# A change to a kernel

A Trainium2 kernel in raw Bass. Each change is traced through the code before it is run; then its result is given, and at the end why.

## The inputs

From the reference program:

~~~python
D_MODEL = 2048
BATCH = 1
SEQ = 256
DEPTH = 2
HEAD_DIM = 128
ATTN_WIDTH = D_MODEL // 2
N_HEADS_A = ATTN_WIDTH // HEAD_DIM
IDX_HEADS = 16
IDX_DIM = 64
INDEX_TOPK = 256
Q_BLOCK = 128
REL_BUCKETS = 32
REL_MAX_DIST = 128
CONV_CH = D_MODEL // 2
CONV_WIDTH = 31
POOL_WINDOWS = (2, 4, 8, 16)
POOL_GROUPS = len(POOL_WINDOWS)
POOL_CH = D_MODEL // POOL_GROUPS
N_GROUPS = 4
EXPERTS_PER_GROUP = 4
N_EXPERTS = N_GROUPS * EXPERTS_PER_GROUP
EXPERT_FF = D_MODEL // 4
INNER_TOPK = 2
IN_SPLITS = (ATTN_WIDTH, HEAD_DIM, HEAD_DIM, IDX_HEADS * IDX_DIM, IDX_DIM, IDX_HEADS, 2 * CONV_CH)
IN_WIDTH = sum(IN_SPLITS)
MIX_WIDTH = ATTN_WIDTH + CONV_CH
N_EVEN = (DEPTH + 1) // 2
N_ODD = DEPTH // 2
NORM_EPS = 1e-6
kernel_name = "dsa_conformer_pool_hmoe_hybrid"
_drawn_inputs = setup_inputs
def setup_inputs(seed: int = 0) -> dict:
    key = jax.random.key(seed)
    ks = jax.random.split(key, 24)
    def nrm(k, shape, scale):
        return jax.random.normal(k, shape, jnp.float32) * scale
    def gain(k, shape):
        return 1.0 + 0.05 * jax.random.normal(k, shape, jnp.float32)
    return {
        "x": nrm(ks[0], (BATCH, SEQ, D_MODEL), 1.0),
        "rel_bias": nrm(ks[1], (REL_BUCKETS, N_HEADS_A), 0.5),
        "mix_norm_e": gain(ks[2], (N_EVEN, D_MODEL)),
        "w_in_e": nrm(ks[3], (N_EVEN, D_MODEL, IN_WIDTH), D_MODEL ** -0.5),
        "q_norm_e": gain(ks[4], (N_EVEN, HEAD_DIM)),
        "k_norm_e": gain(ks[5], (N_EVEN, HEAD_DIM)),
        "conv_w_e": nrm(ks[6], (N_EVEN, CONV_WIDTH, CONV_CH), CONV_WIDTH ** -0.5),
        "conv_b_e": nrm(ks[7], (N_EVEN, CONV_CH), 0.02),
        "conv_ln_g_e": gain(ks[8], (N_EVEN, CONV_CH)),
        "conv_ln_b_e": nrm(ks[9], (N_EVEN, CONV_CH), 0.02),
        "w_out_e": nrm(ks[10], (N_EVEN, MIX_WIDTH, D_MODEL), MIX_WIDTH ** -0.5),
        "mix_norm_o": gain(ks[11], (N_ODD, D_MODEL)),
        "pool_w_o": nrm(ks[12], (N_ODD, POOL_GROUPS, POOL_CH, POOL_CH), POOL_CH ** -0.5),
        "pool_scale_o": gain(ks[13], (N_ODD, D_MODEL)),
        "ffn_norm": gain(ks[14], (DEPTH, D_MODEL)),
        "router_group_w": nrm(ks[15], (DEPTH, D_MODEL, N_GROUPS), D_MODEL ** -0.5),
        "router_group_b": nrm(ks[16], (DEPTH, N_GROUPS), 0.01),
        "router_expert_w": nrm(ks[17], (DEPTH, D_MODEL, N_EXPERTS), D_MODEL ** -0.5),
        "router_expert_b": nrm(ks[18], (DEPTH, N_EXPERTS), 0.01),
        "w_gate": nrm(ks[19], (DEPTH, N_EXPERTS, D_MODEL, EXPERT_FF), D_MODEL ** -0.5),
        "w_up": nrm(ks[20], (DEPTH, N_EXPERTS, D_MODEL, EXPERT_FF), D_MODEL ** -0.5),
        "w_down": nrm(ks[21], (DEPTH, N_EXPERTS, EXPERT_FF, D_MODEL), EXPERT_FF ** -0.5),
    }
def setup_inputs(seed=0):
    import zlib
    import numpy as np
    out = dict(_drawn_inputs(seed))
    spreads = {}
    factors = {'q_norm_e': 2.822,
     'k_norm_e': 2.755,
     'conv_ln_b_e': 3.107,
     'router_group_b': 3.613,
     'router_expert_b': 4.706}
    for name, (base, spread) in spreads.items():
        noise = np.random.default_rng([zlib.crc32(name.encode()), seed]).standard_normal(out[name].shape)
        drawn = base * np.exp(spread * noise) if base else spread * noise
        out[name] = __import__('jax').numpy.asarray(drawn.astype(out[name].dtype))
    for name, factor in factors.items():
        out[name] = (out[name] * factor).astype(out[name].dtype)
    return out
~~~

## The kernel

This version passes the check below. Parts that the changes do not touch are left out, as marked.

~~~python
from contextlib import ExitStack
import numpy as np
import concourse.bass as bass
from concourse import mybir
ALU = mybir.AluOpType
ACT = mybir.ActivationFunctionType
F32 = mybir.dt.float32
I32 = mybir.dt.int32
F32R = mybir.dt.float32r
X = mybir.AxisListType.X
P = 128
D = 2048
SEQ = 256
NT = SEQ // P
KC = D // P
# ... lines 16 to 20 left out
CC = CCH // P
PAD = TAPS - 1
WINDOWS = (2, 4, 8, 16)
NG, EPG = 4, 4
NE = NG * EPG
FF = 512
FC = FF // P
# ... lines 28 to 36 left out
KVW = 256
IKW = 80
RING = 8
BLK = 4 * 512
HALF = BLK // 2
# ... lines 42 to 51 stand in the diff
V_ROWS = 3 * CC + 2
CW_ROWS = TAPS * CC
CW_HALF = CW_ROWS // 2
# ... lines 55 to 66 left out
JOBS = mixer0_jobs()
JOB_AT = {name: i for i, (name, _) in enumerate(JOBS)}
BANKS = dict(JOBS)
# ... lines 70 to 75 left out
def owner_before(name, bank):
    before = [n for n, banks in JOBS[:JOB_AT[name]] if bank in banks]
# ... lines 78 to 83 left out
def build(nc, a):
    x_in, out = a["x"], a["out"]
    ctx = ExitStack()
    with ctx:
        def sb(name, shape, dt=F32):
            return ctx.enter_context(nc.sbuf_tensor(name, shape, dt))
        def sem(name):
            return ctx.enter_context(nc.semaphore(name))
        x_sb = sb("x_sb", [P, NT, D])
        xn = sb("xn", [P, NT * D])
        split_hi = sb("split_hi", [P, SPLITS, HALF], F32R)
# ... lines 95 to 101 stand in the diff
        router_b = sb("router_b", [P, 20])
        ones = sb("ones", [P, P])
        sumsq = sb("sumsq", [P, 4, NT])
        part_sq = sb("part_sq", [P, 4, NT, 4])
        meansq = sb("meansq", [P, 4, NT])
# ... lines 107 to 118 stand in the diff
        def cut(at, *shape):
            n = int(np.prod(shape))
            assert at + n <= WORK, (at, n)
            flat = work[:, at:at + n]
            if len(shape) == 2:
                flat = flat.rearrange("p (a b) -> p a b", b=shape[1])
            if len(shape) == 3:
                flat = flat.rearrange("p (a b c) -> p a b c", b=shape[1], c=shape[2])
            return flat, at + n
        STAGES = 3
        GAIN_AT = CC * (PAD + SEQ) + CC * SEQ
# ... lines 130 to 164 left out
        def cat_cut(at, a, b):
            return [cat[:, at + i * a * b:at + (i + 1) * a * b].rearrange("p (a b) -> p a b", b=b) for i in range(2)]
        hT = cat_cut(0, KC, SEQ)
        convT = cat_cut(0, CC, SEQ)
# ... lines 169 to 186 stand in the diff
        oneh, o3 = cut(o3, NT, NG)
        sel1, o3 = cut(o3, NT, NG)
        sel2, o3 = cut(o3, NT, NG)
        t4a, o3 = cut(o3, NT, NG)
        t4b, o3 = cut(o3, NT, NG)
        el, o3 = cut(o3, NT, EPG)
        ex_g, o3 = cut(o3, NT, NG)
        ex_e, o3 = cut(o3, NT, EPG)
        wgt, o3 = cut(o3, NT, EPG)
        prod, o3 = cut(o3, NT, NE)
        comb, o3 = cut(o3, NT, NPASS * EPG)
        rank_in, o3 = cut(o3, NT, NPASS)
# ... lines 199 to 210 stand in the diff
        CONV_TAPS = CC * TAPS
        router_in = sem("router_in")
# ... lines 213 to 282 left out
        moe = []
        for l in range(2):
            moe.append({n: sem(f"{n}_{l}") for n in (
# ... lines 286 to 292 stand in the diff
        def in_block(kq, col, n):
            return lambda slot: [(ring[:, slot, 0:4 * n].rearrange("p (k n) -> p k n", k=4),
                                  w_in[:, 4 * kq:4 * kq + 4, col:col + n])]
        def kvi_block(kq):
            def parts(slot):
                out = []
                for h in range(2):
                    rows = slice(4 * kq + 2 * h, 4 * kq + 2 * h + 2)
                    both = ring[:, slot, h * HALF:h * HALF + 2 * (KVW + IKW)].rearrange("p (k n) -> p k n", k=2)
# ... lines 302 to 309 left out
        for col in (GA0, GG0, K0, IQ0, IQ0 + 512, GA0 + 512, GG0 + 512, Q0, Q0 + 512):
            mixer_blocks += [kvi_block(kq) if col == K0 else in_block(kq, col, 512) for kq in range(4)]
        DIRECT0 = len(mixer_blocks)
        for half in (0, 2):
# ... lines 314 to 328 left out
        def raw_half(slot, half, n=HALF):
# ... lines 330 to 335 left out
        def unit_done(eng, l, p, e, kind):
            eng.wait_ge(moe[l]["used"], p * (2 * PASS_BLOCKS) + (8 * (UNITS.index((e, kind)) + 1) + SPLITS))
# ... lines 338 to 366 left out
        def _(sp):
# ... lines 368 to 393 left out
            def stream_round(l, base):
                split = moe[l]["lo"]
# ... lines 396 to 407 left out
            for l in range(2):
                for j in range(RING):
# ... lines 410 to 412 left out
                    elif owner < POOL0:
                        sp.wait_ge(moe[0]["lo"], splits_more + 2 * (owner - MOE0[0] + 1))
# ... lines 415 to 418 left out
                sp.wait_ge(moe[l]["route_done"], 1)
                more = sp.value_load(npass_i[0:1, 2 * l + 1:2 * l + 2], min_val=0, max_val=NG)
                with sp.If(more > 0):
                    for j in range(RING):
                        sp.wait_ge(moe[l]["lo"], 2 * (ROUND + j - RING + 1))
                        load_moe(l, 0, j)
                    stream_round(l, ROUND)
                if l == 0:
                    splits_more = more * (2 * PASS_BLOCKS)
                    for g in range(NG):
                        sp.wait_ge(moe[0]["lo"], splits_more + 2 * (ROUND - RING + g + 1))
# ... lines 430 to 432 left out
                else:
                    for i in range(8):
                        t, b = i // 4, i % 4
                        sp.wait_ge(moe[1]["x_moved"], more * 8 + (8 * (NG - 1) + i + 2))
                        cols = slice(b * 512, (b + 1) * 512)
                        sp.dma_start(out[0, t * P:(t + 1) * P, cols], x_sb[:, t, cols]).then_inc(x_stored, 16)
            sp.wait_ge(x_stored, 16 * 8)
        @block.gpsimd
        def _(pool):
# ... lines 442 to 448 left out
            def head_root(n, dst, tmp, src, width):
                nc.gpsimd.tensor_scalar(tmp, src, 1.0 / HD, EPS, ALU.mult, ALU.add).then_inc(head_ms, 1)
                pool.wait_ge(head_ms, n + 1)
                nc.gpsimd.tensor_tensor(dst, tmp, minus_half[:, 0:width], ALU.pow).then_inc(head_rs, 1)
# ... lines 453 to 456 left out
            for i in range(2):
                for t in range(NT):
                    pool.wait_ge(hsq_done, NT * i + t + 1)
                    heads = slice(4 * i, 4 * i + 4)
# ... lines 461 to 481 stand in the diff
                return nc.scalar.activation(out, in_, ACT.Copy, scale=scale)
            act.dma_start(const_sb[:], a["const"]).then_inc(ident_in, 16)
# ... lines 484 to 494 left out
            at = [0]
            def split_to(end):
                for u in range(at[0], end):
# ... lines 498 to 502 left out
                    copy(split_hi[:, u % SPLITS, 0:n], raw_half(b % RING, u % 2, n)).then_inc(mixer_hi, 1)
# ... lines 504 to 523 left out
            copy(cw_sb[:], ps[:, 2, 64:64 + CW_ROWS], 0.5).then_inc(vec_out, 1)
            act.wait_ge(vec_done, 2)
            copy(bias_row, ps[0:HEADS, 3, :]).then_inc(vec_out, 1)
# ... lines 527 to 600 left out
            for i in range(6):
                wait_job(f"pT{i}")
                dst = pT0[:, i * 512:(i + 1) * 512] if i < 2 else pT1[:, (i - 2) // 2, (i % 2) * 512:(i % 2) * 512 + 512]
                copy(dst, ps[:, BANKS[f"pT{i}"][0], :]).then_inc(pT_out, 1)
# ... lines 605 to 609 left out
            for h in range(2):
                act.wait_ge(ln_step, 2 + h)
                half = slice(4 * h, 4 * h + 4)
                nc.scalar.activation(vsq[:, half, :], conv[:, half, :], ACT.Square).then_inc(squared, 1)
            split_past("q1", 4)
            def hi_of_conv(j):
                act.wait_ge(conv_done, j + 1)
                copy(convT[0][:, 2 * j:2 * j + 2, :], conv[:, 2 * j:2 * j + 2, :]).then_inc(conv_hi, 1)
# ... lines 618 to 631 left out
            def moe_act(l):
# ... lines 633 to 644 left out
                def split(p, first, last):
                    for u in range(first, last):
                        if u % 2 == 0:
                            act.wait_ge(m["in"][moe_slot(l, u // 2)],
                                        p * (16 * PASS_BLOCKS // RING) + 16 * (u // 2 // RING + 1))
                        act.wait_ge(m["used"], p * (2 * PASS_BLOCKS) + (u + 1))
                        copy(split_hi[:, u % SPLITS, :], raw_half(moe_slot(l, u // 2), u % 2)).then_inc(m["hi"], 1)
                split(0, 0, 4)
                act.wait_ge(m["exp_in"], 1)
# ... lines 654 to 665 stand in the diff
                    act.dma_start(band, a["band"]).then_inc(band_in, 16)
                    load_router(act, 1)
                def y_hi():
# ... lines 669 to 677 stand in the diff
                            .then_inc(m["th_gate_done"], 1)
                    if not first_pass:
                        split(p, 0, 4)
# ... lines 681 to 694 stand in the diff
                    copy(pickT[:], ps[:, BANK_T, 0:NT * P].rearrange("p (t s) -> p t s", t=NT))
                    copy(comb_slot, ps[:, BANK_T, NT * P:NT * P + EPG]).then_inc(m["misc_out"], 1)
                    for e in range(1, EPG):
                        gate = 8 * UNITS.index((e, "g"))
                        split(p, 19 if e == 1 else gate - 4, gate + 10)
                        turned(e - 1)
                        split(p, gate + 10, gate + 12)
# ... lines 702 to 713 stand in the diff
                one_pass(0, True)
                with act.Fori(1, n) as p:
# ... lines 716 to 724 left out
            for u in range(2 * NG):
                if u == SPLITS:
                    for i in range(8):
                        act.wait_ge(dT_done, i + 1)
                        copy(dT[0][:, 2 * i:2 * i + 2, :], ps[:, i, :].rearrange("p (c s) -> p c s", c=2)).then_inc(pooled_hi, 1)
# ... lines 730 to 733 left out
                copy(split_hi[:, u % SPLITS, :], raw_half((POOL0 + u // 2) % RING, u % 2)).then_inc(pool_hi, 1)
            moe_act(1)
        @block.vector
        def _(dve):
            tt = nc.vector.tensor_tensor
            ts = nc.vector.tensor_scalar
            stt = nc.vector.scalar_tensor_tensor
            nc.vector.memset(minus_half[:], -0.5)
            nc.vector.memset(ones[:], 1.0).then_inc(set_up, 1)
# ... lines 743 to 746 left out
            def norm(i, permuted):
                dve.wait_ge(sq_done, 8 * (i + 1))
                nc.vector.tensor_reduce(sumsq[:, i, :], part_sq[:, i], X, ALU.add).then_inc(sum_done, 1)
# ... lines 750 to 754 left out
                for n in range(4):
                    t, h = (n // 2, n % 2) if permuted else (n % 2, n // 2)
# ... lines 757 to 763 stand in the diff
                        dst, src, by = dst[:, half], src[:, half], by[:, half]
                    stt(out=dst, in0=src, scalar=rstd[:, i, t:t + 1], in1=by, op0=ALU.mult, op1=ALU.mult).then_inc(xn_done, 1)
            def low(dst, full, hi):
                return tt(dst, full, hi.bitcast(F32), ALU.subtract)
            def split_channels():
                for q in range(8):
                    t, kq = q // 4, q % 4
                    at = (slice(None), slice(4 * kq, 4 * kq + 4), slice(t * P, (t + 1) * P))
                    dve.wait_ge(normed_hi, q + 1)
                    low(hT[1][at], ps[:, q, :].rearrange("p (k s) -> p k s", k=4), hT[0][at]).then_inc(xT_out, 1)
# ... lines 774 to 784 left out
            at = [0, 0]
            taps_open = [0]
            def convolve(more):
                end = min(at[1] + more, taps_open[0])
                for n in range(at[1], end):
# ... lines 790 to 794 left out
                    else:
                        dve.wait_ge(conv_step, n - 1)
                        stt(out=conv[:, c, :], in0=uT[:, c, w:w + SEQ], scalar=tap, in1=conv[:, c, :],
                            op0=ALU.mult, op1=ALU.add).then_inc(conv_step, 1)
# ... lines 799 to 895 left out
            for t, (flat, lg) in enumerate(((flat0, logits0), (flat1, bias_sb))):
                wait_job(f"lg{t}")
                first, end = BANKS[f"lg{t}"][0], BANKS[f"lg{t}"][-1] + 1
# ... lines 899 to 909 left out
            def add_x(n, t, bank):
                cols = x_sb[:, t, n * 512:(n + 1) * 512]
# ... lines 912 to 923 left out
            for h in range(2):
                half = conv[:, 4 * h:4 * h + 4, :]
# ... lines 926 to 933 left out
            def scale_conv(j):
                if j == 0:
                    wait_job("rstd")
                two = conv[:, 2 * j:2 * j + 2, :]
                tt(two, two, ps[:, BANKS["rstd"][0], 0:SEQ].unsqueeze(1).to_broadcast([P, 2, SEQ]), ALU.mult).then_inc(ln_step, 1)
            def silu(j):
                dve.wait_ge(th_conv_done, j + 1)
                two = conv[:, 2 * j:2 * j + 2, :]
                stt(out=two, in0=th_conv[:, 2 * j:2 * j + 2, :], scalar=1.0, in1=two, op0=ALU.add, op1=ALU.mult) \
                    .then_inc(conv_done, 1)
            def lo_of_conv(j):
                dve.wait_ge(conv_hi, j + 1)
                two = slice(2 * j, 2 * j + 2)
# ... lines 947 to 964 left out
            def moe_dve(l):
# ... lines 966 to 970 left out
                def split(p, first, last):
                    for u in range(first, last):
                        dve.wait_ge(m["hi"], p * (2 * PASS_BLOCKS) + (u + 1))
                        low(split_lo[:, u % SPLITS, :], raw_half(moe_slot(l, u // 2), u % 2), split_hi[:, u % SPLITS, :]) \
                            .then_inc(m["lo"], 1)
                split(0, 0, 4)
                steps = [0]
                def chain(ins):
                    steps[0] += 1
                    ins.then_inc(m["route_step"], 1)
                    dve.wait_ge(m["route_step"], steps[0])
# ... lines 982 to 987 left out
                col = lambda i: stat[:, i, :].unsqueeze(2)
# ... lines 989 to 994 left out
                chain(tt(oneh, glog, col(0).to_broadcast([P, NT, NG]), ALU.subtract))
                tick_off().then_inc(m["exp_in"], 1)
                dve.wait_ge(m["exp_out"], 1)
# ... lines 998 to 1017 stand in the diff
                chain(tt(el, el, col(3).to_broadcast([P, NT, EPG]), ALU.subtract))
                tick_off().then_inc(m["exp_in"], 1)
                chain(tt(sel1, sel1, sel2, ALU.add))
# ... lines 1021 to 1024 left out
                chain(tt(col(6), col(6), col(2), ALU.mult))
                chain(tt(wgt, wgt, col(6).to_broadcast([P, NT, EPG]), ALU.mult))
                chain(ts(wgt, wgt, 0.5, None, ALU.mult))
# ... lines 1028 to 1034 stand in the diff
                chain(nc.vector.tensor_copy(npass_i[:, 2 * l + 1:2 * l + 2], cnt[:, 1:2]))
                chain(ts(cnt[:, 2:3], cnt[:, 1:2], float(NG), None, ALU.add))
                chain(nc.vector.tensor_copy(npass_i[:, 2 * l:2 * l + 1], cnt[:, 2:3]))
                nc.vector.tensor_copy(comb_now, comb[:, :, 0:EPG])
                tick_off().then_inc(m["x_moved"], 1)
                tick_off().then_inc(m["route_done"], 1)
# ... lines 1041 to 1053 stand in the diff
                    low(y[1][:, cols], ps[:, BANK_Y + b, :], y[0][:, cols]).then_inc(m["y_lo"], 1)
                def add_y(p, i):
                    t, b = i // 4, i % 4
# ... lines 1057 to 1065 stand in the diff
                            op0=ALU.add, op1=ALU.mult).then_inc(m["gated_done"], 1)
                    def times_up(e):
                        dve.wait_ge(m["gated_done"], p * EPG + (e + 1))
                        dve.wait_ge(m["misc_out"], p + 1)
                        unit_done(dve, l, p, e, "u")
                        by_j = lambda t: t.rearrange("p (j k) -> p j k", k=FC)
                        stt(out=act.rearrange("p (k j) -> p j k", k=FC), in0=by_j(gated[:, e % 2, :]),
                            scalar=comb_slot[:, e:e + 1], in1=by_j(ps[:, 2, :]), op0=ALU.mult, op1=ALU.mult) \
# ... lines 1074 to 1089 stand in the diff
                        split(p, at + 4, at + 10)
                        turned_lo(e - 1)
                        split(p, at + 10, at + 12)
                        if e == 1:
                            dve.wait_ge(m["misc_done"], p + 1)
                            pick_tokens(p + 1)
                        split(p, at + 12, at + 13)
                        gate(e)
# ... lines 1098 to 1111 stand in the diff
                with dve.Fori(1, n) as p:
                    one_pass(p)
                for b in range(4):
                    y_lo(more + (NG - 1), b)
                dve.wait_ge(m["x_moved"], more * 8 + (8 * (NG - 1) + 1))
# ... lines 1117 to 1131 left out
            for i in range(8):
# ... lines 1133 to 1138 left out
                tt(mixed[:, i % 2, :], ps[:, i, :], scale_bc[:, g * 512:(g + 1) * 512], ALU.mult).then_inc(mix_step, 1)
                dve.wait_ge(mix_step, 2 * i + 1)
                cols = x_sb[:, t, g * 512:(g + 1) * 512]
                tt(cols, mixed[:, i % 2, :], cols, ALU.add).then_inc(mix_step, 1)
            moe_dve(1)
        @block.tensor
        def _(pe):
            mm = nc.tensor.matmul
            def turn(dst, src, n=P):
                return nc.tensor.transpose(dst, src, ident[0:n, 0:n])
            pe.wait_ge(ident_in, 16)
            pe.wait_ge(set_up, 1)
            def turn_vectors():
# ... lines 1152 to 1156 left out
                mm(ps[0:HEADS, 3, :], rel_sb, one_hot, start=True, stop=True).then_inc(vec_done, 1)
            def turn_x(i, n):
                for q in range(8):
                    t, kq = q // 4, q % 4
# ... lines 1161 to 1167 stand in the diff
                for b in BANKS[name]:
                    if (owner := owner_before(name, b)) is not None:
                        signal, count = emptied(owner)
                        pe.wait_ge(signal, count)
            def product(out, stationary, moving, start, stop, **how):
                (sh, sl), (mh, ml) = stationary, moving
                mm(out, sh, mh, start=start, stop=False, **how)
                mm(out, sh, ml, start=False, stop=False, **how)
                return mm(out, sl, mh, start=False, stop=stop, **how)
            def pick_parts(parts, *index):
                return [part[index] for part in parts]
            ALL = slice(None)
# ... lines 1180 to 1187 left out
            def channels_job(name, between=lambda q: None):
                start_job(name)
                for q in range(8):
                    between(q)
                    w = next_unit(2, 512)
                    for k in range(2):
                        first, end = q == 0 and k == 0, q == 7 and k == 1
# ... lines 1195 to 1373 left out
            def moe_pe(l):
                m = moe[l]
                pe.sem_inc(m["used"], SPLITS)
                turn_x(1 if l == 0 else 3, 1 + l)
                pe.wait_ge(router_in, 16 * 4 * (l + 1))
                for t in range(NT):
                    for k in range(KC):
                        last = mm(ps[:, 2, 32 * t:32 * t + 20], hT32[:, k, t * P:(t + 1) * P], router_w[:, k, :],
# ... lines 1382 to 1413 stand in the diff
                    last.then_inc(m["scattered"], 1)
                def one_pass(p, first_pass=False):
                    unit_no = [0]
                    def weights(k, n):
                        u = unit_no[0]
# ... lines 1419 to 1427 stand in the diff
                            last.then_inc(m["used"], 1)
                            between(q)
                    def turn_act(e):
                        pe.wait_ge(m["act_done"], p * EPG + (e + 1))
                        if e == 0:
                            pe.wait_ge(m["misc_out"], p + 1)
# ... lines 1434 to 1470 stand in the diff
                n = pe.value_load(npass_i[0:1, 2 * l:2 * l + 1], min_val=NG, max_val=2 * NG)
                one_pass(0, True)
# ... lines 1473 to 1479 stand in the diff
                if c % 8 == 0:
                    pe.wait_ge(xn_done, 4 * 2 + 2 * (c // 8) + 2)
                bank, off, g = c // 2, (c % 2) * SEQ, c // 4
# ... lines 1483 to 1498 left out
                    last.then_inc(mix_done, 1)
            moe_pe(1)
# ... lines 1501 to 1507 stand in the diff
    const = np.concatenate([np.eye(P, dtype=np.float32), before, slots, causal, prio, np.eye(P, dtype=np.float32)[::-1]], axis=1)
    dist = np.maximum(255 - np.arange(512), 0)
# ... lines 1510 to 1533 left out
~~~

## The check

Each version is built for the chip and then run in the instruction-level simulator with its race detector on. The run must end, and the outputs must be finite and agree with the reference within bounds. A version can fail by a data race, a semaphore race, a deadlock, NaN or inf, wrong values, a read of memory that it has not written, or a refusal by the build. The simulator fills memory that was never written with NaN and refuses most reads of bytes that still belong to an earlier tile.

## Change 1, to the kernel above

~~~diff
--- before.py
+++ after.py
@@ -42,10 +42,10 @@
 SPLITS = 4
 ROUND = NG * EPG * 12
 PASS_BLOCKS = EPG * 12
-UNITS = [(0, "g"), (0, "u"), (1, "g"), (0, "d"), (1, "u"), (2, "g"), (1, "d"), (2, "u"), (3, "g"), (2, "d"),
-         (3, "u"), (3, "d")]
+UNITS = [(0, "g"), (0, "u"), (1, "g"), (0, "d"), (1, "u"), (2, "g"), (1, "d"), (2, "u"), (3, "g"), (3, "u"),
+         (2, "d"), (3, "d")]
 BANK_U, BANK_T, BANK_Y = 2, 3, 4
-GATHER_BANK = (0, 1, 0, 1)
+GATHER_BANK = (0, 1, 4, 5, 6, 7, 0, 1)
 SCATTER_AT = (1, 3, 5, 7, 9, 11, 13, 14)
 NPASS = 2 * NG + 1
 V_CB, V_LG, V_LB, V_QN, V_KN = 0, CC, 2 * CC, 3 * CC, 3 * CC + 1
@@ -95,7 +95,7 @@
         split_lo = sb("split_lo", [P, SPLITS, HALF], F32R)
         cat = sb("cat", [P, 4 * D], F32R)
         ring = sb("ring", [P, RING, BLK])
-        const_sb = sb("const_sb", [P, 4 * P + SEQ + 8])
+        const_sb = sb("const_sb", [P, 5 * P + SEQ + 8])
         vec_sb = sb("vec_sb", [P, V_ROWS])
         cw_sb = sb("cw_sb", [P, CW_ROWS])
         router_w = sb("router_w", [P, KC, 20])
@@ -107,12 +107,13 @@
         rstd = sb("rstd", [P, 4, NT])
         minus_half = sb("minus_half", [P, 8])
         tick = sb("tick", [P, 24])
-        upside = const_sb[:, 3 * P + SEQ + 8:]
         ident = const_sb[:, 0:P]
         before = const_sb[:, P:2 * P]
-        slot_no = const_sb[:, 2 * P:3 * P]
-        causal = const_sb[:, 3 * P:3 * P + SEQ]
-        prio = const_sb[:, 3 * P + SEQ:3 * P + SEQ + 4]
+        slot_no = const_sb[:, 2 * P:4 * P]
+        causal = const_sb[:, 4 * P:4 * P + SEQ]
+        prio = const_sb[:, 4 * P + SEQ:4 * P + SEQ + 4]
+        upside = const_sb[:, 4 * P + SEQ + 8:]
+        sorted_x = xn[:].rearrange("p (k s) -> p k s", k=KC)
         pickT = sb("pickT", [P, NT, P], F32R)
         WORK = 9968
         work = sb("work", [P, WORK])
@@ -169,18 +170,17 @@
         attnT = xn[:, NT * HEADS * HD:].rearrange("p (h s) -> p h s", h=HEADS)
         dT = cat_cut(0, KC, SEQ)
         hgT = cat_cut(0, KC, P)
-        actT = cat_cut(2 * D, FC, P)
+        actT = [cat_cut(2 * D + i * 2 * FF, FC, P) for i in range(2)]
         y = [cat[:, (2 + i) * D:(3 + i) * D] for i in range(2)]
         scale_bc = gain
         next_gain, o2 = cut(0, D)
         mixed, o2 = cut(o2, 2, 512)
         band, _ = cut(GAIN_AT + D + STAGES * 512, NT, 4 * SEQ)
         hT32, _ = cut(0, KC, SEQ)
-        stage, end = cut(GAIN_AT + D, STAGES, 512)
         th_gate, o3 = cut(0, 2, 512)
         gated, o3 = cut(o3, 2, 512)
         act, o3 = cut(o3, 512)
-        pick, o3 = cut(o3, NT, P)
+        pick, o3 = cut(o3, NT, 2 * P)
         comb_now, o3 = cut(o3, NT, EPG)
         comb_slot, o3 = cut(o3, EPG)
         lgt, o3 = cut(o3, NT, 20)
@@ -199,12 +199,16 @@
         gmax, o3 = cut(o3, NT, 1)
         stat, o3 = cut(o3, 8, NT)
         cnt, o3 = cut(o3, NG)
+        lower, o3 = cut(o3, NT, NG)
+        late, o3 = cut(o3, NT, 1)
+        window, o3 = cut(o3, NPASS)
         assert o3 <= GAIN_AT
         vec_rows = conv.rearrange("p a b -> p (a b)")[:, 0:3 * P].rearrange("p (a b) -> p a b", a=3)
         one_hot = conv.rearrange("p a b -> p (a b)")[0:BUCKETS, 512:1024]
         rel_sb = conv.rearrange("p a b -> p (a b)")[0:BUCKETS, 1024:1024 + HEADS]
         bias_row = conv.rearrange("p a b -> p (a b)")[0:HEADS, 1536:2048]
         npass_i = sb("npass_i", [P, 4], I32)
+        window_i = sb("window_i", [P, 2 * NPASS], I32)
         ps = ctx.enter_context(nc.psum_tensor("ps", [P, 8, 512], F32))
         bias_dram = nc.dram_tensor("bias_dram", [HEADS, 512], F32, kind="Internal").ap()
         CHUNK_PAIRS = ((0, 1), (2, 3), (4, 5), (6, 7))
@@ -286,7 +290,7 @@
                 "router_done", "route_step", "exp_out", "exp_in", "rank_done", "route_done", "pick_ready", "gathered", "gather_out",
                 "rank_in", "misc_done", "misc_out", "th_gate_done", "gated_done", "act_done",
                 "actT_done", "actT_out", "slots_hi",
-                "actT_hi", "staged", "y_hi", "y_lo", "scattered", "x_moved", "hi", "lo", "used")})
+                "actT_hi", "sorted_out", "y_hi", "y_lo", "scattered", "x_moved", "hi", "lo", "used")})
             moe[l]["in"] = [sem(f"moe_in{l}_{s}") for s in range(RING)]
         w_in = a["w_in_e"][0].rearrange("(p k) n -> p k n", k=KC)
         w_out = a["w_out_e"][0].rearrange("(c p) n -> p c n", p=P)
@@ -461,21 +465,9 @@
                     head_root(1 + NT * i + t, hrs[:, t, heads], hms[:, t, heads], hsq[:, t, heads], 4)
             pool.wait_ge(ln_step, 4)
             nc.gpsimd.tensor_tensor(rstd_conv, rvar, minus_half[:, 0:NT], ALU.pow).then_inc(ln_pool, 1)
-            def add_passes(l):
-                m = moe[l]
-                pool.wait_ge(m["route_done"], 1)
-                n = pool.value_load(npass_i[0:1, 2 * l:2 * l + 1], min_val=NG, max_val=2 * NG)
-                with pool.Fori(1, n) as p:
-                    for i in range(8):
-                        t, b = i // 4, i % 4
-                        pool.wait_ge(m["staged"], (p - 1) * 8 + (i + 1))
-                        cols = x_sb[:, t, b * 512:(b + 1) * 512]
-                        nc.gpsimd.tensor_tensor(cols, stage[:, i % STAGES, :], cols, ALU.add).then_inc(m["x_moved"], 1)
             root(1)
-            add_passes(0)
             root(2)
             root(3)
-            add_passes(1)
         @block.scalar
         def _(act):
             def copy(out, in_, scale=1.0):
@@ -654,12 +646,16 @@
                 nc.scalar.activation(ex_g, oneh, ACT.Exp).then_inc(m["exp_out"], 1)
                 act.wait_ge(m["exp_in"], 2)
                 nc.scalar.activation(ex_e, el, ACT.Exp).then_inc(m["exp_out"], 1)
-                def slots_hi(p, q):
-                    act.wait_ge(m["gathered"], p * 4 + (q + 1))
-                    copy(hgT[0][:, 4 * q:4 * q + 4, :], ps[:, GATHER_BANK[q], :].rearrange("p (k s) -> p k s", k=4)) \
-                        .then_inc(m["slots_hi"], 1)
-                for q in range(4):
-                    slots_hi(0, q)
+                def slots_hi(p, q, w):
+                    if q == 0:
+                        unit_done(act, l, p - 1, EPG - 1, "u")
+                    copy(hgT[0][:, 4 * q:4 * q + 4, :], sorted_x[:, 4 * q:4 * q + 4, bass.ds(w, P)]).then_inc(m["slots_hi"], 1)
+                for i in range(8):
+                    act.wait_ge(m["gathered"], i + 1)
+                    two = slice(2 * i, 2 * i + 2)
+                    both = ps[:, GATHER_BANK[i], :].rearrange("p (k s) -> p k s", k=2)
+                    copy(hgT[0][:, two, :], both[:, :, 0:P]).then_inc(m["slots_hi"], 1)
+                    copy(sorted_x[:, two, :], both).then_inc(m["sorted_out"], 1)
                 act.wait_ge(m["route_done"], 1)
                 if l == 0:
                     load_gain(2, a["mix_norm_o"])
@@ -669,9 +665,10 @@
                     for b in range(4):
                         copy(y[0][:, b * 512:(b + 1) * 512], ps[:, BANK_Y + b, :]).then_inc(m["y_hi"], 1)
                 def one_pass(p, first_pass=False):
+                    w = act.value_load(window_i[0:1, bass.ds(p + (l * NPASS + 1), 1)], min_val=0, max_val=P)
                     def turned(e):
                         act.wait_ge(m["actT_done"], p * EPG + (e + 1))
-                        copy(actT[0], ps[:, BANK_T, :].rearrange("p (k s) -> p k s", k=FC)).then_inc(m["actT_hi"], 1)
+                        copy(actT[e % 2][0], ps[:, BANK_T, :].rearrange("p (k s) -> p k s", k=FC)).then_inc(m["actT_hi"], 1)
                     def tanh(e):
                         unit_done(act, l, p, e, "g")
                         nc.scalar.activation(th_gate[:, e % 2, :], ps[:, e % 2, :], ACT.Tanh, scale=0.5) \
@@ -681,14 +678,6 @@
                         y_hi()
                     for u in range(4, 19):
                         split(p, u, u + 1)
-                        if not first_pass and u - 3 in SCATTER_AT:
-                            i = SCATTER_AT.index(u - 3)
-                            act.wait_ge(m["scattered"], (p - 1) * 8 + (i + 1))
-                            if i == 0:
-                                act.wait_ge(m["x_moved"], (p - 1) * 8 + 1)
-                            if i >= STAGES:
-                                act.wait_ge(m["x_moved"], (p - 1) * 8 + (i - STAGES + 2))
-                            copy(stage[:, i % STAGES, :], ps[:, BANK_Y + i % 4, :]).then_inc(m["staged"], 1)
                         if u == 10:
                             tanh(0)
                     act.wait_ge(m["misc_done"], p + 1)
@@ -702,12 +691,16 @@
                         tanh(e)
                         if e < EPG - 1:
                             split(p, gate + 12, gate + 20)
-                    split(p, gate + 12, 92)
-                    for q in range(3):
-                        slots_hi(p + 1, q)
+                    split(p, gate + 12, 84)
+                    slots_hi(p + 1, 0, w)
+                    split(p, 84, 88)
                     turned(EPG - 1)
+                    split(p, 88, 90)
+                    slots_hi(p + 1, 1, w)
+                    split(p, 90, 92)
+                    slots_hi(p + 1, 2, w)
                     split(p, 92, 94)
-                    slots_hi(p + 1, 3)
+                    slots_hi(p + 1, 3, w)
                     split(p, 94, 96)
                 more = act.value_load(npass_i[0:1, 2 * l + 1:2 * l + 2], min_val=0, max_val=NG)
                 n = act.value_load(npass_i[0:1, 2 * l:2 * l + 1], min_val=NG, max_val=2 * NG)
@@ -757,7 +750,7 @@
                     dst, src, by = xn[:, t * D:(t + 1) * D], x_sb[:, t, :], next_gain if i == 3 else gain
                     if permuted:
                         half = slice(8 * h, 8 * h + 8)
-                        dst = dst.rearrange("p (k j) -> p k j", k=KC)[:, half, :]
+                        dst = sorted_x[:, half, t * P:(t + 1) * P]
                         src, by = [z.rearrange("p (j k) -> p k j", k=KC)[:, half, :] for z in (src, by)]
                     else:
                         half = slice(h * D // 2, (h + 1) * D // 2)
@@ -998,20 +991,29 @@
                 chain(nc.vector.tensor_reduce(col(1), ex_g, X, ALU.add))
                 chain(nc.vector.reciprocal(col(2), col(1)))
                 first_max(oneh, glog, col(0))
+                chain(tt(lower, prio.unsqueeze(1).to_broadcast([P, NT, NG]), gmax.to_broadcast([P, NT, NG]), ALU.is_lt))
                 tick_off().then_inc(m["rank_in"], 1)
                 p4 = prod.rearrange("p t (g e) -> p t g e", g=NG)
                 chain(tt(p4, lgt[:, :, NG:20].rearrange("p t (g e) -> p t g e", g=NG),
                          oneh.unsqueeze(3).to_broadcast([P, NT, NG, EPG]), ALU.mult))
                 chain(nc.vector.tensor_reduce(el, prod.rearrange("p t (g e) -> p t e g", g=NG), X, ALU.add))
                 dve.wait_ge(m["rank_done"], 1)
-                rank = ps[:, BANK_T, 0:16].rearrange("p (t c) -> p t c", t=NT)[:, :, 0:NG]
-                chain(stt(out=rank_in[:, :, 0:NG], in0=rank, scalar=1.0, in1=oneh, op0=ALU.add, op1=ALU.mult))
-                chain(ts(rank_in[:, :, NG:2 * NG], rank_in[:, :, 0:NG], -1.0 - P, None, ALU.add))
-                chain(ts(rank_in[:, :, 0:NG], rank_in[:, :, 0:NG], -1.0, None, ALU.add))
+                place = ps[:, BANK_T, 0:16].rearrange("p (t c) -> p t c", t=NT)[:, :, 0:NG]
+                chain(tt(t4b, place, oneh, ALU.mult))
+                chain(nc.vector.tensor_reduce(col(7), t4b, X, ALU.add))
+                for t in range(NT):
+                    last = ts(pick[:, t, :], slot_no, stat[:, 7, t:t + 1], None, ALU.is_equal)
+                last.then_inc(m["pick_ready"], 1)
+                rank = ps[:, BANK_T, 32:48].rearrange("p (t c) -> p t c", t=NT)[:, :, 0:NG]
+                chain(stt(out=t4a, in0=rank, scalar=float(P), in1=oneh, op0=ALU.is_ge, op1=ALU.mult))
+                chain(nc.vector.tensor_reduce(late, t4a, X, ALU.max))
+                nc.vector.memset(window[:, NG:], float(P))
+                chain(ts(window[:, 0:NG], ps[:, BANK_T, 24:24 + NG], float(P), None, ALU.min))
+                for t in range(NT):
+                    ts(rank_in[:, t, 0:NG], window[:, 0:NG], -1.0, stat[:, 7, t:t + 1], ALU.mult, ALU.add)
+                ts(rank_in[:, :, NG:2 * NG], col(7).to_broadcast([P, NT, NG]), -float(P), None, ALU.add)
                 nc.vector.memset(rank_in[:, :, 2 * NG:], -1.0)
-                for t in range(NT):
-                    last = ts(pick[:, t, :], slot_no, rank_in[:, t, 0:1], None, ALU.is_equal)
-                last.then_inc(m["pick_ready"], 1)
+                chain(nc.vector.tensor_copy(window_i[:, l * NPASS:(l + 1) * NPASS], window))
                 first_max(sel1, el, col(3))
                 chain(stt(out=t4b, in0=sel1, scalar=NEG, in1=el, op0=ALU.mult, op1=ALU.add))
                 first_max(sel2, t4b, col(4))
@@ -1028,7 +1030,8 @@
                 c4 = comb[:, :, 0:NE].rearrange("p t (g e) -> p t g e", g=NG)
                 chain(tt(c4, wgt.unsqueeze(2).to_broadcast([P, NT, NG, EPG]),
                          oneh.unsqueeze(3).to_broadcast([P, NT, NG, EPG]), ALU.mult))
-                nc.vector.tensor_copy(comb[:, :, NE:2 * NE], comb[:, :, 0:NE])
+                chain(tt(comb[:, :, NE:2 * NE], comb[:, :, 0:NE], late.to_broadcast([P, NT, NE]), ALU.mult))
+                chain(tt(comb[:, :, 0:NE], comb[:, :, 0:NE], comb[:, :, NE:2 * NE], ALU.subtract))
                 nc.vector.memset(comb[:, :, 2 * NE:], 0.0)
                 chain(nc.vector.tensor_reduce(cnt[:, 0:1], ps[:, BANK_T, 16:16 + NG], X, ALU.max))
                 chain(ts(cnt[:, 1:2], cnt[:, 0:1], float(P), float(NG), ALU.is_gt, ALU.mult))
@@ -1041,13 +1044,12 @@
                 def pick_tokens(p):
                     nc.vector.tensor_copy(comb_now, comb[:, :, bass.ds(p * EPG, EPG)])
                     for t in range(NT):
-                        last = ts(pick[:, t, :], slot_no, rank_in[:, t, bass.ds(p, 1)], None, ALU.is_equal)
+                        last = ts(pick[:, t, 0:P], slot_no[:, 0:P], rank_in[:, t, bass.ds(p, 1)], None, ALU.is_equal)
                     last.then_inc(m["pick_ready"], 1)
-                def slots_lo(p, q):
-                    dve.wait_ge(m["slots_hi"], p * 4 + (q + 1))
+                def slots_lo(p, q, w):
+                    dve.wait_ge(m["slots_hi"], p * 4 + (q + 5))
                     part = (slice(None), slice(4 * q, 4 * q + 4))
-                    low(hgT[1][part], ps[:, GATHER_BANK[q], :].rearrange("p (k s) -> p k s", k=4), hgT[0][part]) \
-                        .then_inc(m["gather_out"], 1)
+                    low(hgT[1][part], sorted_x[:, 4 * q:4 * q + 4, bass.ds(w, P)], hgT[0][part]).then_inc(m["gather_out"], 1)
                 def y_lo(p, b):
                     dve.wait_ge(m["y_hi"], p * 4 + (b + 1))
                     cols = slice(b * 512, (b + 1) * 512)
@@ -1057,9 +1059,13 @@
                     dve.wait_ge(m["scattered"], p * 8 + (i + 1))
                     cols = x_sb[:, t, b * 512:(b + 1) * 512]
                     tt(cols, ps[:, BANK_Y + b, :], cols, ALU.add).then_inc(m["x_moved"], 1)
-                for q in range(4):
-                    slots_lo(0, q)
+                for i in range(8):
+                    dve.wait_ge(m["slots_hi"], i + 1)
+                    two = slice(2 * i, 2 * i + 2)
+                    low(hgT[1][:, two, :], ps[:, GATHER_BANK[i], :].rearrange("p (k s) -> p k s", k=2)[:, :, 0:P],
+                        hgT[0][:, two, :]).then_inc(m["gather_out"], 1)
                 def one_pass(p, first_pass=False):
+                    w = dve.value_load(window_i[0:1, bass.ds(p + (l * NPASS + 1), 1)], min_val=0, max_val=P)
                     def gate(e):
                         dve.wait_ge(m["th_gate_done"], p * EPG + (e + 1))
                         stt(out=gated[:, e % 2, :], in0=th_gate[:, e % 2, :], scalar=1.0, in1=ps[:, e % 2, :],
@@ -1074,16 +1080,22 @@
                             .then_inc(m["act_done"], 1)
                     def turned_lo(e):
                         dve.wait_ge(m["actT_hi"], p * EPG + (e + 1))
-                        low(actT[1], ps[:, BANK_T, :].rearrange("p (k s) -> p k s", k=FC), actT[0]).then_inc(m["actT_out"], 1)
+                        low(actT[e % 2][1], ps[:, BANK_T, :].rearrange("p (k s) -> p k s", k=FC), actT[e % 2][0]) \
+                            .then_inc(m["actT_out"], 1)
                     if not first_pass:
                         split(p, 0, 4)
                     for i in range(12):
                         if not first_pass and i < 4:
                             y_lo(p - 1, i)
                         split(p, 4 + i, 5 + i)
+                        if not first_pass and i in SCATTER_AT:
+                            add_y(p - 1, SCATTER_AT.index(i))
                         if i == 8:
                             gate(0)
-                    split(p, 16, 20)
+                    for u in range(16, 20):
+                        split(p, u, u + 1)
+                        if not first_pass and u - 4 in SCATTER_AT:
+                            add_y(p - 1, SCATTER_AT.index(u - 4))
                     times_up(0)
                     for e in range(1, EPG):
                         at = 8 * UNITS.index((e, "g"))
@@ -1098,14 +1110,19 @@
                         if e < EPG - 1:
                             split(p, at + 13, at + 28)
                             times_up(e)
-                    split(p, at + 13, 92)
+                    split(p, at + 13, 84)
                     times_up(EPG - 1)
-                    for q in range(3):
-                        slots_lo(p + 1, q)
+                    split(p, 84, 86)
+                    slots_lo(p + 1, 0, w)
+                    split(p, 86, 89)
                     turned_lo(EPG - 1)
-                    split(p, 92, 94)
-                    slots_lo(p + 1, 3)
-                    split(p, 94, 96)
+                    split(p, 89, 91)
+                    slots_lo(p + 1, 1, w)
+                    split(p, 91, 93)
+                    slots_lo(p + 1, 2, w)
+                    split(p, 93, 95)
+                    slots_lo(p + 1, 3, w)
+                    split(p, 95, 96)
                 more = dve.value_load(npass_i[0:1, 2 * l + 1:2 * l + 2], min_val=0, max_val=NG)
                 n = dve.value_load(npass_i[0:1, 2 * l:2 * l + 1], min_val=NG, max_val=2 * NG)
                 one_pass(0, True)
@@ -1161,7 +1178,7 @@
                     if kq % 2 == 0:
                         pe.wait_ge(xn_done, 4 * i + 2 * t + kq // 2 + 1)
                     for k in range(4 * kq, 4 * kq + 4):
-                        last = turn(ps[:, q, (k % 4) * P:(k % 4 + 1) * P], xn[:, t * D + k * P:t * D + (k + 1) * P])
+                        last = turn(ps[:, q, (k % 4) * P:(k % 4 + 1) * P], sorted_x[:, k, t * P:(t + 1) * P])
                     last.then_inc(xT_done, 1)
                 pe.wait_ge(xT_out, 8 * (n + 1))
             def start_job(name):
@@ -1382,32 +1399,36 @@
                                   start=(k == 0), stop=(k == KC - 1))
                 last.then_inc(m["router_done"], 1)
                 pe.wait_ge(m["rank_in"], 1)
-                mm(ps[:, BANK_T, 0:NG], before, oneh[:, 0, :], start=True, stop=True)
-                mm(ps[:, BANK_T, 8:8 + NG], ones[:], oneh[:, 0, :], start=True, stop=False)
-                mm(ps[:, BANK_T, 8:8 + NG], before, oneh[:, 1, :], start=False, stop=True)
-                mm(ps[:, BANK_T, 16:16 + NG], ones[:], oneh[:, 0, :], start=True, stop=False)
-                mm(ps[:, BANK_T, 16:16 + NG], ones[:], oneh[:, 1, :], start=False, stop=True).then_inc(m["rank_done"], 1)
-                def gather(p, quads=range(4)):
-                    pe.wait_ge(m["pick_ready"], p + 1)
-                    for q in quads:
-                        if q >= 2:
-                            pe.wait_ge(m["gather_out"], p * 4 + (q - 1))
-                        for k in range(4 * q, 4 * q + 4):
-                            for t in range(NT):
-                                last = mm(ps[:, GATHER_BANK[q], (k % 4) * P:(k % 4 + 1) * P],
-                                          xn[:, t * D + k * P:t * D + (k + 1) * P], pick[:, t, :],
-                                          start=(t == 0), stop=(t == NT - 1))
-                        last.then_inc(m["gathered"], 1)
-                gather(0)
+                for t in range(NT):
+                    cols = slice(8 * t, 8 * t + NG)
+                    mm(ps[:, BANK_T, cols], before, oneh[:, t, :], start=True, stop=False)
+                    if t:
+                        mm(ps[:, BANK_T, cols], ones[:], oneh[:, 0, :], start=False, stop=False)
+                    mm(ps[:, BANK_T, cols], ones[:], lower[:, 0, :], start=False, stop=False)
+                    mm(ps[:, BANK_T, cols], ones[:], lower[:, 1, :], start=False, stop=True)
+                for at, what in ((16, oneh), (24, lower)):
+                    mm(ps[:, BANK_T, at:at + NG], ones[:], what[:, 0, :], start=True, stop=False)
+                    mm(ps[:, BANK_T, at:at + NG], ones[:], what[:, 1, :], start=False, stop=True)
+                mm(ps[:, BANK_T, 32:32 + NG], before, oneh[:, 0, :], start=True, stop=True)
+                mm(ps[:, BANK_T, 40:40 + NG], before, oneh[:, 1, :], start=True, stop=False)
+                mm(ps[:, BANK_T, 40:40 + NG], ones[:], oneh[:, 0, :], start=False, stop=True).then_inc(m["rank_done"], 1)
+                pe.wait_ge(m["pick_ready"], 1)
+                for i in range(8):
+                    if i >= 6:
+                        pe.wait_ge(m["gather_out"], i - 5)
+                        pe.wait_ge(m["sorted_out"], i - 5)
+                    for k in (2 * i, 2 * i + 1):
+                        for t in range(NT):
+                            last = mm(ps[:, GATHER_BANK[i], (k % 2) * SEQ:(k % 2 + 1) * SEQ],
+                                      sorted_x[:, k, t * P:(t + 1) * P], pick[:, t, :], start=t == 0, stop=t == NT - 1)
+                    last.then_inc(m["gathered"], 1)
                 pe.wait_ge(m["route_done"], 1)
-                def scatter(p, i, last_pass=False):
+                def scatter(p, i):
                     t, b = i // 4, i % 4
                     if t == 0:
                         pe.wait_ge(m["y_lo"], p * 4 + (b + 1))
-                    elif last_pass:
+                    else:
                         pe.wait_ge(m["x_moved"], p * 8 + (b + 2))
-                    else:
-                        pe.wait_ge(m["staged"], p * 8 + (b + 1))
                     for part in range(2):
                         last = mm(ps[:, BANK_Y + b, :], pickT[:, t, :], y[part][:, b * 512:(b + 1) * 512],
                                   start=part == 0, stop=part == 1)
@@ -1419,9 +1440,11 @@
                         unit_no[0] += 1
                         pe.wait_ge(m["lo"], p * (2 * PASS_BLOCKS) + (u + 1))
                         return unit(u % SPLITS, k, n)
-                    def project(bank, between=lambda q: None):
+                    def project(bank, between=lambda q: None, fresh=False):
                         for q in range(8):
                             w = weights(2, 512)
+                            if fresh and (first_pass or q % 2 == 0):
+                                pe.wait_ge(m["gather_out"], q + 1 if first_pass else p * 4 + (q // 2 + 5))
                             for k in range(2):
                                 last = product(ps[:, bank, :], pick_parts(hgT, ALL, 2 * q + k), pick_parts(w, ALL, k),
                                                q == 0 and k == 0, q == 7 and k == 1)
@@ -1434,37 +1457,36 @@
                         for k in range(FC):
                             last = turn(ps[:, BANK_T, k * P:(k + 1) * P], act[:, k * P:(k + 1) * P])
                         last.then_inc(m["actT_done"], 1)
-                    def down(e):
+                    def down(e, between=lambda n: None):
                         pe.wait_ge(m["actT_out"], p * EPG + (e + 1))
                         if e == 0 and not first_pass:
-                            pe.wait_ge(m["staged"], p * 8)
+                            pe.wait_ge(m["x_moved"], p * 8 + 1)
                         for k in range(FC):
                             for half in range(2):
+                                between(2 * k + half)
                                 w = weights(2, 512)
                                 for n in range(2):
-                                    last = product(ps[:, BANK_Y + 2 * half + n, :], pick_parts(actT, ALL, k),
+                                    last = product(ps[:, BANK_Y + 2 * half + n, :], pick_parts(actT[e % 2], ALL, k),
                                                    pick_parts(w, ALL, n), e == 0 and k == 0, e == EPG - 1 and k == FC - 1)
                                 last.then_inc(m["used"], 1)
-                    pe.wait_ge(m["gather_out"], p * 4 + 4)
                     def beside_first(u):
                         if not first_pass and u in SCATTER_AT:
                             scatter(p - 1, SCATTER_AT.index(u))
                         if u == 15:
+                            pe.wait_ge(m["pick_ready"], p + 1)
                             for t in range(NT):
-                                turn(ps[:, BANK_T, t * P:(t + 1) * P], pick[:, t, :])
+                                turn(ps[:, BANK_T, t * P:(t + 1) * P], pick[:, t, 0:P])
                             for t in range(NT):
-                                last = mm(ps[:, BANK_T, SEQ:SEQ + EPG], pick[:, t, :], comb_now[:, t, :],
+                                last = mm(ps[:, BANK_T, SEQ:SEQ + EPG], pick[:, t, 0:P], comb_now[:, t, :],
                                           start=(t == 0), stop=(t == NT - 1))
                             last.then_inc(m["misc_done"], 1)
                     for e, kind in UNITS:
                         if kind == "g":
-                            project(e % 2, (lambda q: turn_act(e - 1) if q == 5 else None) if e else beside_first)
+                            project(e % 2, (lambda q: turn_act(e - 1) if q == 5 else None) if e else beside_first, e == 0)
                         elif kind == "u":
                             project(BANK_U, (lambda q: None) if e else (lambda q: beside_first(8 + q)))
-                            if e == EPG - 1:
-                                gather(p + 1, range(3))
-                                turn_act(e)
-                                gather(p + 1, range(3, 4))
+                        elif e == EPG - 2:
+                            down(e, lambda n: turn_act(EPG - 1) if n == 4 else None)
                         else:
                             down(e)
                 more = pe.value_load(npass_i[0:1, 2 * l + 1:2 * l + 2], min_val=0, max_val=NG)
@@ -1473,7 +1495,7 @@
                 with pe.Fori(1, n) as p:
                     one_pass(p)
                 for i in range(8):
-                    scatter(more + (NG - 1), i, True)
+                    scatter(more + (NG - 1), i)
             moe_pe(0)
             pe.wait_ge(band_in, 16)
             for c in range(KC):
@@ -1501,7 +1523,7 @@
 def shape_constants():
     i = np.arange(P)
     before = (i[:, None] < i[None, :]).astype(np.float32)
-    slots = np.broadcast_to(i.astype(np.float32), (P, P))
+    slots = np.broadcast_to(np.arange(2 * P, dtype=np.float32), (P, 2 * P))
     s = np.arange(SEQ)
     causal = np.where(s[None, :] - P <= i[:, None], 0.0, NEG).astype(np.float32)
     prio = np.broadcast_to(np.array([4, 3, 2, 1, 0, 0, 0, 0], np.float32), (P, 8))
~~~

### Trace

1. Hunks in order.
- UNITS: swaps (3,"u") and (2,"d"). GATHER_BANK: eight entries, banks 0,1,4,5,6,7,0,1.
- `const_sb`: one P wider, slices moved; `sorted_x` views `xn`.
- `actT`: two buffers in `cat`; `stage` gone; `pick` is 2P wide.
- New `lower`, `late`, `window`, `window_i`; semaphore `staged` becomes `sorted_out`.
- Pool: `add_passes` removed.
- ACT: eight first-gather copies plus `sorted_x` copies; later passes use `slots_hi(p, q, w)` from SBUF; staging removed.
- DVE: permuted norm layout, place/late/window arithmetic, windowed `slots_lo`, `add_y` on every pass.
- PE: `turn_x` source, rank matmuls in bank 3, one gather of 8 chunks, `fresh` waits, new order of turns and downs, scatter waits.
- Host constants: `slots` 256 wide.

2. Constants. The host concatenation is 128+128+256+256+8+128 = 904 columns, and `5 * P + SEQ + 8` = 904. The slices start at 0, 128, 256, 512, 768 and 776, so each lands on its own part.

3. Routing arithmetic. `lower` is prio < gmax. If `gmax` holds the chosen group's priority (the body of `first_max` is left out), the sum over tokens is the start of group g. Bank 3 columns 8t..8t+3 hold rank plus start, 16 counts, 24 starts, 32 and 40 ranks. Each `start=True` clears bits across the bank, but every group is finished before the next starts, so no partial sum is lost. `window` = min(start,128); a token with rank < 128 has place minus window below 128; later ranks go to passes 4..7 with window 128. `comb` is divided by `late` accordingly. Tokens of other groups in a window carry zero in `comb`. This arithmetic holds.

4. `window_i`. Is it written before ACT loads it? The chained copy precedes `route_done`, and ACT waits `route_done` before `one_pass(0, True)`. The largest index is 7+9+1 = 17, inside 18. On DVE, `chain` waits for the copy.

5. `sorted_x` in the norm. Step (t=0,h=1) now writes xn columns 2048 and up, where `attnT` lies. `norm` first waits `sq_done` 8*(i+1), that is, all blocks of both t. The squares need the finished residual, so the output products are over. `turn_x` waits 2*t + kq//2 + 1, which matches the (t,h) order and halves k 0..7, 8..15.

6. `actT` and `y`. `actT[0]` is cat 4096..5119 and `actT[1]` 5120..6143, both inside `y[0]`. `y_hi` follows `split(p,0,4)`, whose last wait is used >= 96p+4, so every down of the earlier pass has ended. Scatters sit in PE order before `turn_act(0)`. `turned(2)` follows down(0), `turned(3)` follows down(1). Bank 3 is overwritten by `turn_act(3)` only after down(2) waited `actT_out` p*4+3. No overlap.

7. Counts for later passes. `slots_hi` and `gather_out` reach 8 at first. For p=1, chunk q waits 4+q+5 = 9..12; `fresh` waits 9,10,11,12 at q=0,2,4,6. `slots_hi(p+1,0,w)` waits used >= 96p + 8*10 + 4, so units 0..79, the last readers of `hgT`, are over. These agree.

8. Deadlock near the pass end. ACT unit 87 needs used 96p+88, units to 83, with lo 84 given before `times_up(3)`. `turn_act(3)` before unit 84 needs `act_done` 4, given after unit 79. ACT unit 91 needs unit 87, lo 88, given by `split(p, 86, 89)`. Unit 88 needs `turned_lo(3)`, which follows that split. The chain advances. Scatter 4 waits x_moved 8p+2, given by the first `add_y` above the initial tick.

9. First gather, PSUM. PE: i=0..5 use banks 0,1,4,5,6,7. i=6 waits gather_out >= 1 and sorted_out >= 1, then writes bank 0; i=7 waits 2 and 2, then writes bank 1. Reuse within the gather is ordered. ACT also copies bank 0 into `sorted_x` after incrementing `slots_hi`, while DVE may read that bank for `low`. Both are reads; the Trainium skill's PSUM page counts two engines reading one bank and quadrant at once as a collision. That is possible on every i.

10. Who protects banks 0 and 1 after i=7? The question is the first gate product, `project(e % 2, ..., e == 0)`, which writes bank 0. The old code had `pe.wait_ge(m["gather_out"], p * 4 + 4)` ahead of the units; it is removed. After the gather PE waits `route_done` 1. DVE raises it before entering its eight-chunk loop, so it says nothing of that loop. Then in pass 0, q=0: `weights` waits lo >= 1, already given by `split(0, 0, 4)` before routing. The new wait is `gather_out` >= q + 1 = 1, already passed by gather i=6. The next PE instruction is the product with `start` true into `ps[:, 0, :]`.

11. Readers of that bank at this point. PE got past i=7 with `gather_out` >= 2. DVE must still run its i=6 step, `low(..., ps[:, GATHER_BANK[6], :]...)` on bank 0, giving gather_out 7. ACT must do both copies of bank 0 for i=6, giving slots_hi 7 and sorted_out 7. PE at q=0 asks for neither; at q=6 it finally asks for gather_out 7, after q=0..5 have already written bank 0. Nothing ever asks sorted_out >= 7. So a PE write and ACT/DVE reads of bank 0 are unordered. If PE is early, chunk 12..13 of `hgT` and `sorted_x` take product data, and values would go wrong as well. It does not depend on the routing outcome.

12. Bank 1 for i=7: the first product there is unit (1,"g"), after q=7 of (0,"g") waited gather_out 8. That orders DVE, and the later ACT split copies order ACT's last copy by its FIFO. Only bank 0 is exposed.

13. Weighing. Steps 2 to 8 close. Step 11 is a missing order on every run in pass 0 of layer 0, between PE writing bank 0 and the sixth-index readers. Step 9 is a lesser conflict of the same class. A race detector should meet this before the outputs are compared, so the forecast is a data race, with wrong values as the second possibility.

Verdict before the run: it fails with a data race (chance of passing: 7 in 100).

### Result

The version failed with a data race.

~~~text
PsumBankConflict: PSUM bank conflict (core 0): DVE READ(ps) and the earlier Activation READ(ps) both use PSUM bank 0, partitions 0-31, and nothing orders them: the earlier instruction is Activation instruction #227 and engine DVE is only synchronized with Activation instructions through #226.
Prior Instruction I-2350 : ACT Activation out=[dt.float32@xn_set:[[4096, 128], [1, 512]]] in=[dt.float32@ps_set:[[4096, 128], [1, 512]], 0, 1, 0] func=ActivationFunctionType.Copy  update:S[sorted_out_0]++1
Current Instruction I-5256 : DVE TensorTensor wait:S[slots_hi_0]>=1 out=[dt.float32r@cat_set+2048:[[8192, 128], [1, 256]]] in=[dt.float32@ps_set:[[4096, 128], [256, 2], [1, 128]], dt.float32@cat_set:[[8192, 128], [1, 256]]] op=AluOpType.subtract  update:S[gather_out_0]++1
~~~

## Trying a fix

Step 9: Activation #227, the `sorted_out` copy, is unordered with DVE's `low`, which `slots_hi` synchronizes only through #226. DVE must wait for `sorted_out`. Steps 10 and 11's bank 0 overwrite needs PE to wait for `gather_out` 7, which then covers both readers.

~~~diff
--- before.py
+++ after.py
@@ -1061,5 +1061,5 @@
                     tt(cols, ps[:, BANK_Y + b, :], cols, ALU.add).then_inc(m["x_moved"], 1)
                 for i in range(8):
-                    dve.wait_ge(m["slots_hi"], i + 1)
+                    dve.wait_ge(m["sorted_out"], i + 1)
                     two = slice(2 * i, 2 * i + 2)
                     low(hgT[1][:, two, :], ps[:, GATHER_BANK[i], :].rearrange("p (k s) -> p k s", k=2)[:, :, 0:P],
@@ -1424,4 +1424,5 @@
                     last.then_inc(m["gathered"], 1)
                 pe.wait_ge(m["route_done"], 1)
+                pe.wait_ge(m["gather_out"], 7)
                 def scatter(p, i):
                     t, b = i // 4, i % 4
~~~

`sorted_out` i + 1 follows both ACT copies of chunk i, so each DVE read is ordered after them. `gather_out` 7 then puts the first gate product behind every reader of bank 0, and q == 7 still asks for 8 before bank 1 is reused. Neither eight-chunk loop waits on anything PE does after its gather, so no cycle forms, and the counts of later passes stay the same. The main risk is a second fault in later passes or in a left-out line. Chance of passing: 82 in 100.

The patched version passed the check.

The run confirms the patched version in the simulator; it was not run on a chip. The patch cures the reported conflict. No run tested the `gather_out` 7 hunk alone, so its need rests on the code. It gives up DVE's read beside ACT's second copy, and makes the `fresh` waits of q=0..6 in pass 0 redundant. Giving chunk 6 a bank other than 0 or 1, with waits for that bank's own earlier and later users, might replace that hunk.

## Why change 1 failed

The rule comes from the message and the Trainium skill's PSUM page alike: two engines on one bank and quadrant collide, reads against reads included. The page reports an error status and wrong data from colliding readers, so on a chip the results are at risk whenever the two reads overlap in time.

The kernel before the change had one ACT read per gathered chunk, and `slots_hi` rode on it.

The trace in hindsight. Step 9 names the reported pair exactly, yet step 13 ranks it "a lesser conflict" and rests the forecast on step 11, which no run shows.

Step 11's core holds: before PE's first product into bank 0, nothing waits for chunk 6's readers. Its extent is false: "at q=6 it finally asks for gather_out 7, after q=0..5". At q=4 `weights` waits `lo` >= 5, and DVE gives only 4 before its eight-chunk loop ends, so q=0..3 are exposed.

The patched version orders both places. Its pass supports steps 2 to 8 in the simulator. Step 3 rested on the left-out `first_max`.

To carry over. When a second PSUM copy is added after the one that carries the semaphore, check that every other engine waiting on that semaphore stays off the bank, in the quadrants that the copy reads, until the later copy is done, even if both only read. When a gather's last use of a bank is followed by the next product's first write to it, check that the write is ordered after that chunk's readers, by a wait of its own or through other waits.
